# A change to a kernel

A Trainium2 kernel in raw Bass. Each change is traced through the code before it is run; then its result is given, and at the end why.

## The inputs

From the reference program:

~~~python
D_MODEL = 1024
BATCH = 1
SEQ = 512
DEPTH = 1
RET_HEADS = 4
RET_QK_DIM = 128
RET_V_DIM = 256
RET_CHUNK = 128
RET_QK_WIDTH = RET_HEADS * RET_QK_DIM
RET_V_WIDTH = RET_HEADS * RET_V_DIM
ROPE_BASE = 10000.0
SGU_GROUPS = 4
SGU_GROUP_DIM = 256
SGU_CHUNK = 128
SGU_WIDTH = SGU_GROUPS * SGU_GROUP_DIM
IN_WIDTHS = (RET_QK_WIDTH, RET_QK_WIDTH, RET_V_WIDTH, RET_V_WIDTH, SGU_WIDTH, SGU_WIDTH, D_MODEL, D_MODEL)
IN_WIDTH = 7168
IN_SPLITS = (512, 1024, 2048, 3072, 4096, 5120, 6144)
PEER_HEADS = 8
PEER_N_KEYS = 128
PEER_N_EXPERTS = PEER_N_KEYS * PEER_N_KEYS
PEER_KEY_DIM = 256
PEER_HALF = PEER_KEY_DIM // 2
PEER_TOPK = 16
PEER_TOKEN_BLOCK = 128
N_MOD = 6
EPS = 1e-6
_first_inputs = first_inputs
_narrow_inputs = first_inputs
CHUNK = 64
GDN_HEADS = 4
GDN_DK = 128
GDN_DV = 128
CONV_W = 4
GLA_HEADS = 4
GLA_DK = 64
GLA_DV = 128
GLA_RANK = 16
GLA_NORMALIZER = 16.0
HGRN_HEADS = 4
HGRN_EXPAND = 128
HGRN_DV = 128
LB_FLOOR = 1e-30
N_EXPERTS = 16
N_GROUPS = 4
def setup_inputs(seed=0):
    out = dict(first_inputs(seed))
    for name, value in second_inputs(seed + 1).items():
        if name != "x":
            out[name + "_2"] = value
    for name, value in third_inputs(seed + 2).items():
        if name != "x":
            out[name + "_3"] = value
    return out
def setup_inputs(seed=0):
    import zlib
    import numpy as np
    out = dict(_drawn_inputs(seed))
    spreads = {}
    factors = {}
    for name, (base, spread) in spreads.items():
        noise = np.random.default_rng([zlib.crc32(name.encode()), seed]).standard_normal(out[name].shape)
        drawn = base * np.exp(spread * noise) if base else spread * noise
        out[name] = __import__('jax').numpy.asarray(drawn.astype(out[name].dtype))
    for name, factor in factors.items():
        out[name] = (out[name] * factor).astype(out[name].dtype)
    return out
~~~

## The kernel

This version passes the check below. Parts that the changes do not touch are left out, as marked.

~~~python
from collections import namedtuple
from contextlib import ExitStack, contextmanager
from itertools import chain, count
import numpy as np
import concourse.bass as bass
from concourse import mybir
F32 = mybir.dt.float32
U32 = mybir.dt.uint32
F32R = mybir.dt.float32r
ACT = mybir.ActivationFunctionType
ALU = mybir.AluOpType
AX = mybir.AxisListType
# ... lines 13 to 74 left out
    start, core.splits = core.splits, min(end, 2 * len(core.plan))
# ... lines 76 to 80 left out
def split_piece(nc, core, dve, c, half, cols=PIECE):
# ... lines 82 to 127 left out
def project(nc, core, name, xT, runs, kt=KD, loads=(), beside=None, aside=None, after=None, deferred=False):
# ... lines 129 to 319 left out
def project_along(nc, core, name, xT, runs, banks, side, kt=KD):
# ... lines 321 to 436 left out
def copy_transposed(nc, core, act, nf, dst, transposed, copied=None):
# ... lines 438 to 447 left out
def transpose(nc, core, name, src, dst, nf=KD):
# ... lines 449 to 459 left out
def row_stats(nc, core, dve, src, mv, width, groups, first=0):
# ... lines 461 to 474 left out
def inverse_root(nc, core, pool, v, eps, ready, done, number=0):
    pool.wait_ge(ready, number + 1)
    nc.gpsimd.tensor_scalar(v, v, eps, None, ALU.add).then_inc(done, 1)
    pool.wait_ge(done, 2 * number + 1)
    nc.gpsimd.tensor_tensor(v, v, core.minus_half[:, 0:v.shape[1], :], ALU.pow).then_inc(done, 1)
def norm(nc, core, name, src, dst, dstT, eps, rms, gain, shift, rows=()):
    with stage(nc, name, "rows_loaded", "var_ready", "root_ready", "scaled_ready", "centred", "gained", "normed", "transposed", "copied") as (
            block, rows_loaded, var_ready, root_ready, scaled_ready, centred, gained, normed, transposed, copied):
        mv = core.mv[:, 0:NT, :]
        last_done = normed if shift is None else gained
        @block.gpsimd
        def _(pool):
            for step in range(NT + 2):
                if step < NT:
                    inverse_root(nc, core, pool, mv[:, step:step + 1, 1:2], eps, var_ready, root_ready, step)
# ... lines 490 to 538 left out
def closing(nc, core, name, src, yT, how, x, h, eps, rms, gain, shift, loads=(), rows=()):
# ... lines 540 to 546 left out
    mv = core.mv[:, 0:NT, :]
    with stage(nc, name, "loaded", "rows_loaded", "turned", "raised", "lowered", "summed", "var_ready", "root_ready", "cast", "normed", "transposed", "copied") as (
# ... lines 549 to 627 left out
        def _(pool):
            for t in range(NT):
                inverse_root(nc, core, pool, mv[:, t:t + 1, 1:2], eps, var_ready, root_ready, t)
# ... lines 631 to 798 left out
    n, s, H = p.n, p.s, RET_HEADS
# ... lines 800 to 973 left out
        mv = core.mv[:, 24 + i:25 + i, :]
# ... lines 975 to 1008 left out
    n, s, H = p.n, p.s, RET_HEADS
# ... lines 1010 to 1017 left out
            dve.wait_ge(p.rotary_loaded, 32)
        dve.wait_ge(*p.freed(1, i))
        heads, to = heads_of(p.a[:, i, :]), heads_of(core.h[:, t, :])
        cos = p.cosine[:, t, :].unsqueeze(1).to_broadcast([P, 2 * H, 64])
        sin = p.sine[:, t, :].unsqueeze(1).to_broadcast([P, 2 * H, 64])
        a = ra.rearrange("p (h f) -> p h f", f=64)
        b = rb.rearrange("p (h f) -> p h f", f=64)
        nc.vector.tensor_tensor(to[:, :, 0, :], heads[:, :, 0, :], cos, ALU.mult)
        nc.vector.tensor_tensor(to[:, :, 1, :], heads[:, :, 0, :], sin, ALU.mult)
        nc.vector.tensor_tensor(a, heads[:, :, 1, :], sin, ALU.mult)
        nc.vector.tensor_tensor(b, heads[:, :, 1, :], cos, ALU.mult)
        dve.drain()
        nc.vector.tensor_tensor(to[:, :, 0, :], to[:, :, 0, :], a, ALU.subtract)
        nc.vector.tensor_tensor(to[:, :, 1, :], to[:, :, 1, :], b, ALU.add).then_inc(s.rotated, 1)
        dve.drain()
        yield
    dve.wait_ge(s.decay_loaded, 16)
    for h in range(H):
        if h and not p.alone:
            dve.wait_ge(s.summed, h)
        for tile, known in p.score_order:
            dve.wait_ge(s.scored, H if p.alone else len(p.score_order) * h + known)
            nc.vector.scalar_tensor_tensor(p.shares(h, tile, None), p.scores(h, tile), RET_QK_DIM ** -0.5, p.decay(h, tile),
                                           ALU.mult, ALU.mult).then_inc(s.weighted, 1)
        yield
    dve.wait_ge(s.kept_y, H)
    part = lambda g: p.a[:, g // H, (g % H) * RET_DV:(g % H + 1) * RET_DV]
    row_stats(nc, core, dve, part, core.mv[:, 0:n * H, :], RET_DV, n * H)
    dve.drain().then_inc(s.var_ready, 1)
    yield
    dve.wait_ge(s.root_ready, 2)
    for i, t in enumerate(p.tiles):
        for g in range(H * i, H * (i + 1)):
            nc.vector.tensor_scalar(part(g), part(g), core.mv[:, g, 0:1], core.mv[:, g, 1:2], ALU.subtract, ALU.mult)
        dve.drain()
        dve.wait_ge(s.gained, i + 1)
        nc.vector.tensor_tensor(p.a[:, i, :], p.a[:, i, :], core.x[:, t, :], ALU.mult).then_inc(s.normed, 1)
        yield
    for i in range(n):
        dve.wait_ge(*p.freed(11, i))
        row_stats(nc, core, dve, lambda g: p.sv(i), core.mv[:, 16 + i:17 + i, :], D, 1, 12 + 2 * i)
        dve.drain().then_inc(s.var_ready, 1)
        yield
    dve.wait_ge(s.ln_loaded, 32)
    for i in range(n):
        dve.wait_ge(s.root_ready, 2 * (2 + i))
        nc.vector.tensor_scalar(p.sv(i), p.sv(i), core.mv[:, 16 + i, 0:1], core.mv[:, 16 + i, 1:2], ALU.subtract, ALU.mult)
        dve.drain()
        nc.vector.tensor_tensor(p.sv(i), p.sv(i), p.ln_gain, ALU.mult)
        dve.drain()
        nc.vector.tensor_tensor(p.sv(i), p.sv(i), p.ln_shift, ALU.add).then_inc(s.svnormed, 1)
        yield
    dve.wait_ge(p.mixer_b_loaded, 16)
    for i in range(n):
        dve.wait_ge(s.mixed, i + 1)
        dve.wait_ge(*p.freed(13, i))
        for g in range(SGU_GROUPS):
            at = slice(g * SGU_DIM, (g + 1) * SGU_DIM)
            done = nc.vector.scalar_tensor_tensor(p.c[:, i, at], p.mixed_at(i, g), p.mixer_b[:, g:g + 1], p.c[:, i, at], ALU.add, ALU.mult)
        done.then_inc(s.gated, 1)
        yield
    if p.spread_dve is not None:
        yield from p.spread_dve(dve)
    if p.alone:
        return
    for i in range(n):
        lower(CLOSED, i, 0)
        lower(CLOSED, i, 1)
        yield
def mixer_pool_side(nc, core, pool, p):
    n, s, H = p.n, p.s, RET_HEADS
    def mask():
        pool.wait_ge(s.mixer_loaded, 16)
        nc.gpsimd.affine_select(out=p.mixer, in_=p.mixer, compare_op=ALU.is_ge, fill=0.0, base=0,
                                pattern=[[0, SGU_GROUPS], [1, P]], channel_multiplier=-1).then_inc(s.masked, 1)
    if p.alone:
# ... lines 1094 to 1104 stand in the diff
    for i in range(n):
        inverse_root(nc, core, pool, core.mv[:, 16 + i:17 + i, 1:2], 1e-6, s.var_ready, s.root_ready, 1 + i)
        yield
    for i in range(n):
        inverse_root(nc, core, pool, core.mv[:, 24 + i:25 + i, 1:2], 1e-6, s.var_ready, s.root_ready, 1 + n + i)
        yield
WARMING = 4
def first_rows(nc, core, d, mod, c_col, gain, plain_hT, ada_ring, wide, ada_landed, piece_landed):
    ring = over(nc, core.hT_whole, "ada_ring", [P, SLOTS, ADA_LINE])
    rows = mod[:, 0:2, :].rearrange("p a f -> p (a f)")
    mv = core.mv[:, 0:NT, :]
    h = core.h
    chunks = mixer_chunks(d)
    turned = lambda n: plain_hT[:, n // 2, 0, n % 2 * 4:n % 2 * 4 + 4, :]
    with stage(nc, "entry", "zeroed", "c_loaded", "bias_loaded", "gain_loaded", "silu_done", "used", "multiplied", "summed", "shift_ready",
               "rest_loaded", "squared", "root_ready", "centred", "normed", "transposed", "copied", *[f"landed{n}" for n in range(SLOTS)], *[f"x_loaded{t}" for t in range(NT)]) as (
                block, zeroed, c_loaded, bias_loaded, gain_loaded, silu_done, used, multiplied, summed, shift_ready,
                rest_loaded, squared, root_ready, centred, normed, transposed, copied, *loads):
        landed, x_loaded = loads[0:SLOTS], loads[SLOTS:]
        @block.sync
        def _(sp):
            for k in range(KD):
                if 2 <= k < NT + 2:
                    sp.dma_start(core.x[:, k - 2, :], d["x"][0, (k - 2) * P:(k - 1) * P, :]).then_inc(x_loaded[k - 2], 16)
                if k >= SLOTS:
                    sp.wait_ge(used, k - SLOTS + 1)
                sp.dma_start(ring[:, k % SLOTS, :], ada_lines(d, 0, k)).then_inc(landed[k % SLOTS], 16)
            for q in range(WIDE_SLOTS):
                n, half = ALONE_PIECES[q]
                sp.dma_start(wide[q].rearrange("p (k n) -> p k n", k=KD // 2), chunks[n][half]).then_inc(piece_landed[q], 16)
                if q < ADA_SLOTS:
                    sp.dma_start(ada_ring[q], ada_lines(d, *LATER_LINES[q])).then_inc(ada_landed[q], 16)
        @block.gpsimd
        def _(pool):
            nc.gpsimd.memset(mod[:, 0:2, :], 0.0).then_inc(zeroed, 1)
            nc.gpsimd.memset(mod[:, 2:6, :], 0.0).then_inc(zeroed, 1)
            for t in range(NT):
                pool.wait_ge(squared, t + 1)
                nc.gpsimd.tensor_scalar(mv[:, t:t + 1, 1:2], mv[:, t:t + 1, 1:2], 1.0 / D, 1e-6, ALU.mult, ALU.add).then_inc(root_ready, 1)
                pool.wait_ge(root_ready, 2 * t + 1)
                nc.gpsimd.tensor_tensor(mv[:, t:t + 1, 1:2], mv[:, t:t + 1, 1:2], core.minus_half[:, 0:1, :], ALU.pow).then_inc(root_ready, 1)
        @block.scalar
        def _(act):
            act.dma_start(c_col[:], d["c_col"]).then_inc(c_loaded, 16)
            act.wait_ge(zeroed, 1)
            act.dma_start(rows[0:1, :], d["b_ada"][:, 0:ADA_LINE]).then_inc(bias_loaded, 16)
            act.dma_start(gain, d["norm1_g"][0, :].partition_broadcast(P)).then_inc(gain_loaded, 16)
            act.wait_ge(c_loaded, 16)
            nc.scalar.activation(c_col[:], c_col[:], ACT.Silu).then_inc(silu_done, 1)
            act.wait_ge(zeroed, 2)
            act.dma_start(mod[0:1, 2:6, :].rearrange("p a f -> p (a f)"), d["b_ada"][:, ADA_LINE:]).then_inc(rest_loaded, 16)
            for t in range(NT):
                act.wait_ge(root_ready, 2 * t + 2)
                nc.scalar.activation(h[:, t, :], core.x[:, t, :], ACT.Copy, scale=mv[:, t, 1:2]).then_inc(centred, 1)
            for q in range(2):
                act.wait_ge(summed, q + 3)
                nc.scalar.copy(mod[:, 0, q * BANK:(q + 1) * BANK], core.ps[:, q, :]).then_inc(shift_ready, 1)
            for n in range(2 * NT):
                act.wait_ge(transposed, n + 1)
                nc.scalar.copy(turned(n), transposed_view(core, n)).then_inc(copied, 1)
            act.wait_ge(rest_loaded, 16)
        @block.tensor
        def _(pe):
            for t in range(NT):
                pe.wait_ge(x_loaded[t], 16)
                for _ in range(WARMING):
                    nc.tensor.matmul(core.ps[:, 7, :], core.ones[:], core.x[:, t, 0:BANK], start=True, stop=True)
            for n, q in enumerate((2, 3, 0, 1)):
                pe.wait_ge(multiplied, n // 2 + 1)
                nc.tensor.matmul(core.ps[:, q, :], core.ones[:], rows[:, q * BANK:(q + 1) * BANK], start=True, stop=True).then_inc(summed, 1)
            for t in range(NT):
                pe.wait_ge(normed, t + 1)
                transpose_tile(nc, core, t, KD, h, transposed)
        @block.vector
        def _(dve):
            def line(k):
                dve.wait_ge(landed[k % SLOTS], 16 * (k // SLOTS + 1))
                add_lines(nc, dve, rows, ring[:, k % SLOTS, :], c_col[:, k:k + 1]).then_inc(used, 1)
            def measure(t):
                dve.wait_ge(x_loaded[t], 16)
                nc.vector.tensor_tensor_reduce(out=h[:, t, :], in0=core.x[:, t, :], in1=core.x[:, t, :], scale=1.0, scalar=0.0, op0=ALU.mult,
                                               op1=ALU.add, accum_out=mv[:, t, 1:2]).then_inc(squared, 1)
            dve.wait_ge(silu_done, 1)
            dve.wait_ge(bias_loaded, 16)
            for k in range(KD - 1):
                line(k)
                if 2 <= k < NT + 2:
                    measure(k - 2)
            k = KD - 1
            dve.wait_ge(landed[k % SLOTS], 16 * (k // SLOTS + 1))
            for q in (1, 0):
                at = slice(q * D, (q + 1) * D)
                add_lines(nc, dve, rows[:, at], ring[:, k % SLOTS, at], c_col[:, k:k + 1]).then_inc(multiplied, 1)
            dve.wait_ge(gain_loaded, 16)
            for q in range(2):
                dve.wait_ge(summed, q + 1)
                at = slice(q * BANK, (q + 1) * BANK)
                nc.vector.scalar_tensor_tensor(mod[:, 1, at], core.ps[:, 2 + q, :], 1.0, gain[:, at], ALU.add, ALU.mult)
            dve.drain()
            dve.wait_ge(shift_ready, 2)
            for t in range(NT):
                dve.wait_ge(centred, t + 1)
                nc.vector.tensor_tensor(h[:, t, :], h[:, t, :], mod[:, 1, :], ALU.mult)
                dve.drain()
                nc.vector.tensor_tensor(h[:, t, :], h[:, t, :], mod[:, 0, :], ALU.add).then_inc(normed, 1)
PEER_HEADS, PEER_KEYS, TOPK = 8, 128, 16
PICKS = PEER_HEADS * TOPK
PAIRS = 2 * PEER_HEADS
LOWEST = -3.0e38
UNITS = 4
UNIT_HEADS = PEER_HEADS // UNITS
# ... lines 1216 to 1225 stand in the diff
NORM_PICKS = (8, 24, 26, 28, 30, 34, 46)
ROOT_PICKS = (24, 40)
def slot_order():
    order = [(0, 1, 2, 5, 6, 7)[n % 6] for n in range(NARROW_PICKS)] + [3, 4]
    while len(order) < WIDE_PICKS:
        order.append(order[-8])
    last = lambda slot: max(n for n in range(len(order)) if order[n] == slot)
    while len(order) < HEAD_PICKS + 5:
        order.append(min(range(5), key=last))
    order += [8, 5, 6, 9, 7, 10, 11, 12]
    while len(order) < TOTAL_PICKS:
        order.append(order[-SLOTS_UV])
    return order[0:TOTAL_PICKS]
PICK_SIGNALS = ("key_scored", "copied", "read", "shifted", "raised", "routed", "shared", "dotted", "activated", "weighed", "taken", "steps_ready", "x_kept")
class Picks:
    def __init__(self, nc, buffers):
        self.expert, self.sub_s, self.sub_i, self.sub_f, self.top_i, self.digit, self.digit_f, self.key_f, self.steps, self.total, self.gates, self.score, self.weight = buffers
        self.signals = [nc.alloc_semaphore(f"pick_{s}") for s in PICK_SIGNALS]
        (self.key_scored, self.copied, self.read, self.shifted, self.raised, self.routed, self.shared,
         self.dotted, self.activated, self.weighed, self.taken, self.steps_ready, self.x_kept) = self.signals
        self.arrived = [nc.alloc_semaphore(f"pick_arrived{b}") for b in range(SLOTS_UV)]
        self.slot_of = slot_order()
        self.turn_of = turns_before(self.slot_of)
        self.last_of = previous_in(self.slot_of)
        self.issued = 0
    def early_end(self, slot):
        return max(n + 1 for n in range(EARLY_PICKS) if self.slot_of[n] == slot)
    def first_after(self, taken):
        return min(n for n in range(TOTAL_PICKS) if self.last_of[n] is not None and self.last_of[n] >= taken)
def route(nc, dve, k, m, values, spare_keys, sums, spare_sums):
    H, K, Q = UNIT_HEADS, TOPK, UNIT_PICKS
    t, j = divmod(m, UNITS)
    top = k.gates[:, t % 2, H * j:H * (j + 1), :]
    cand = sums.rearrange("p h (i j) -> p h i j", i=K)
    def key_digit(a, op, by):
        nc.vector.tensor_single_scalar(k.digit[:], k.top_i[:].rearrange("p h k -> p (h k)"), by, op)
        dve.drain()
        nc.vector.tensor_copy(k.digit_f[:], k.digit[:])
        yield
        dve.drain()
        hit = cand.rearrange("p h i j -> p (h i) j")
        ids = k.sub_f[:].rearrange("p (h a) k -> p h a k", a=2)
        nc.vector.tensor_tensor(hit, k.steps[:].unsqueeze(1).to_broadcast([P, Q, K]),
                                k.digit_f[:].unsqueeze(2).to_broadcast([P, Q, K]), ALU.is_equal)
        yield
        dve.drain()
        nc.vector.tensor_tensor(cand, cand, ids[:, :, a, :].unsqueeze(2).to_broadcast([P, H, K, K]), ALU.mult)
        yield
        dve.drain()
        nc.vector.tensor_reduce(k.key_f[:, a, :], hit, AX.X, ALU.add)
        yield
        dve.drain()
    dve.wait_ge(k.copied, m + 1)
    for g in range(UNIT_PAIRS + 1):
        if g < UNIT_PAIRS:
            nc.vector.max(k.sub_s[:, g, 0:8], values(g))
        if g:
            nc.vector.max_index(k.sub_i[:, g - 1, 0:8], k.sub_s[:, g - 1, 0:8], values(g - 1))
            nc.vector.match_replace(spare_keys[:, g - 1, :], k.sub_s[:, g - 1, 0:8], values(g - 1), LOWEST)
        yield
        dve.drain()
    for g in range(UNIT_PAIRS + 1):
        if g < UNIT_PAIRS:
            nc.vector.max(k.sub_s[:, g, 8:16], spare_keys[:, g, :])
        if g:
            nc.vector.max_index(k.sub_i[:, g - 1, 8:16], k.sub_s[:, g - 1, 8:16], spare_keys[:, g - 1, :])
        yield
        dve.drain()
    nc.vector.tensor_copy(k.sub_f[:], k.sub_i[:])
    half = k.sub_s[:].rearrange("p (h a) k -> p h a k", a=2)
    nc.vector.tensor_tensor(cand, half[:, :, 0, :].unsqueeze(3).to_broadcast([P, H, K, K]),
                            half[:, :, 1, :].unsqueeze(2).to_broadcast([P, H, K, K]), ALU.add)
    yield
    dve.drain().then_inc(k.read, 1)
    for h in range(H):
        nc.vector.max(top[:, h, 0:8], sums[:, h, :])
    yield
    dve.drain()
    for h in range(H):
        nc.vector.max_index(k.top_i[:, h, 0:8], top[:, h, 0:8], sums[:, h, :])
        nc.vector.match_replace(spare_sums[:, h, :], top[:, h, 0:8], sums[:, h, :], LOWEST)
        yield
    dve.drain()
    for h in range(H):
        nc.vector.max(top[:, h, 8:16], spare_sums[:, h, :])
    yield
    dve.drain()
    for h in range(H):
        nc.vector.max_index(k.top_i[:, h, 8:16], top[:, h, 8:16], spare_sums[:, h, :])
    yield
    dve.drain()
    nc.vector.tensor_tensor(top[:, :, 1:K], top[:, :, 1:K], top[:, :, 0:1].to_broadcast([P, H, K - 1]), ALU.subtract)
    dve.drain()
    nc.vector.memset(top[:, :, 0:1], 0.0).then_inc(k.shifted, 1)
    yield
    yield from key_digit(0, ALU.logical_shift_right, 4)
    yield from key_digit(1, ALU.bitwise_and, K - 1)
    nc.vector.scalar_tensor_tensor(k.expert[:, t, Q * j:Q * (j + 1)], k.key_f[:, 0, :], float(PEER_KEYS), k.key_f[:, 1, :],
                                   ALU.mult, ALU.add).then_inc(k.routed, 1)
    dve.wait_ge(k.raised, m + 1)
    nc.vector.tensor_reduce(k.total[:], top, AX.X, ALU.add)
    dve.drain()
    nc.vector.reciprocal(k.total[:], k.total[:])
    dve.drain()
    nc.vector.tensor_tensor(top, top, k.total[:].unsqueeze(2).to_broadcast([P, H, K]), ALU.mult).then_inc(k.shared, 1)
    yield
    dve.drain()
TO_SHIFTED, ROUTE_STEPS = 17, 26
def raise_scores(nc, act, k, m):
    t, j = divmod(m, UNITS)
    top = k.gates[:, t % 2, UNIT_HEADS * j:UNIT_HEADS * (j + 1), :]
    act.wait_ge(k.shifted, m + 1)
    nc.scalar.activation(top, top, ACT.Exp).then_inc(k.raised, 1)
def start_gather(nc, pool, k, rows, n):
    t, i = divmod(n, PICKS)
    nc.gpsimd.indirect_dma_start(
        out=k.slots[k.slot_of[n]], out_offset=None, in_=rows,
        in_offset=bass.IndirectOffsetOnAxis(ap=k.expert[:, t, i:i + 1], axis=0),
    ).then_inc(k.arrived[k.slot_of[n]], 16)
def dot_pick(nc, core, dve, k, n):
    t, i = divmod(n, PICKS)
    dve.wait_ge(k.arrived[k.slot_of[n]], 16 * (k.turn_of[n] + 1))
    u = k.slots[k.slot_of[n]][:, 0:D]
    nc.vector.tensor_tensor_reduce(out=u, in0=u, in1=core.h[:, t, :], scale=1.0, scalar=0.0, op0=ALU.mult, op1=ALU.add,
                                   accum_out=k.score[:, i:i + 1]).then_inc(k.dotted, 1)
def weigh_picks(nc, act, k, lo, hi):
    if lo == hi:
        return
    act.wait_ge(k.dotted, hi)
    nc.scalar.activation(k.weight[:, lo:hi], k.score[:, lo:hi], ACT.Gelu).then_inc(k.activated, hi - lo)
    act.wait_ge(k.activated, hi)
    act.wait_ge(k.shared, (hi - 1) // UNIT_PICKS + 1)
    for n in range(lo, hi):
        gate = k.gates[:, 0].rearrange("p h k -> p (h k)")[:, n:n + 1]
        nc.scalar.activation(k.weight[:, n:n + 1], k.weight[:, n:n + 1], ACT.Copy, scale=gate).then_inc(k.weighed, 1)
def add_pick(nc, core, dve, k, n):
    v, total, weight = k.slots[k.slot_of[n]][:, D:2 * D], core.x[:, 0, :], k.weight[:, n:n + 1]
    dve.wait_ge(k.weighed, n + 1)
    if n == 0:
        dve.wait_ge(k.x_kept, 16)
        nc.vector.tensor_scalar(total, v, weight, None, ALU.mult).then_inc(k.taken, 1)
    else:
        dve.drain()
        nc.vector.scalar_tensor_tensor(total, v, weight, total, ALU.mult, ALU.add).then_inc(k.taken, 1)
BESIDE_SIGNALS = ("rotary_loaded", "norm2_loaded", "keys_loaded", "mixer_b_loaded", "ada_used", "spread", "cleared", "gain_made", "rows_kept")
ALONE_AT = {"pe": [6, 7, 9, 9, 9, 9, 9, 9, 9, 14, 28, 31, 33, 33, 33, 34, 34, 34, 35, 35, 35, 38],
            "act": [6, 9, 9, 9, 9, 14, 31, 33, 33, 33, 34, 34, 34, 35, 35, 35, 38],
            "dve": [4, 7, 7, 7, 7, 9, 12, 24, 25, 29, 36]}
# ... lines 1374 to 1382 stand in the diff
    return REST_DOTS[q] - sum(REST_TAKEN[q])
def dots_between(q):
    return REST_DOTS[q] - REST_TAKEN[q][1]
def first_mixer(nc, core, d, mod, c_col, a, b, c, k, kept_rows, kept_x, by_tile, plain_hT, wide, landed, ada_ring, ada_landed, mixer_b, rows_uv):
    H = RET_HEADS
    room = core.tmp[:].rearrange("p a n -> p (a n)")
    kept_keys = room[:, 0:512].rearrange("p (h n) -> p h n", h=H)
    lines = LATER_LINES
    halves_of = lambda h: slice(4 * h, 4 * h + 4)
    chunks, queries = mixer_chunks(d), query_chunks(d)
    qT = over(nc, core.x, "alone_queries", [P, PAIRS, P], skip=D)
    keysT = k.slots[1].rearrange("p (g n) -> p g n", g=PAIRS)
    unit_scores = k.slots[3].rearrange("p (g n) -> p g n", g=PAIRS)
    spare_keys = k.slots[4][:, 0:512].rearrange("p (g n) -> p g n", g=UNIT_PAIRS)
    sums = k.slots[4][:, 512:1024].rearrange("p (h n) -> p h n", h=UNIT_HEADS)
    spare_sums = k.slots[4][:, 1024:1536].rearrange("p (h n) -> p h n", h=UNIT_HEADS)
    with stage(nc, "mixer", *[f"alone_{s}" for s in PASS_SIGNALS], *[f"rest_{s}" for s in PASS_SIGNALS], *BESIDE_SIGNALS) as (block, *sems):
        one = Pass(sems[0:len(PASS_SIGNALS)], (0,), ALONE_PIECES)
        two = Pass(sems[len(PASS_SIGNALS):2 * len(PASS_SIGNALS)], (1, 2, 3), REST_PIECES)
        rotary_loaded, norm2_loaded, keys_loaded, mixer_b_loaded, ada_used, spread, cleared, gain_made, rows_kept = sems[2 * len(PASS_SIGNALS):]
        for p in (one, two):
            p.a, p.c, p.values, p.mixer_b = a, c, b, mixer_b
            p.cosine = room[:, 1536:1792].rearrange("p (t f) -> p t f", t=NT)
            p.sine = room[:, 1792:2048].rearrange("p (t f) -> p t f", t=NT)
            p.rotary, p.rotary_loaded = (room[:, 512:1024], room[:, 1024:1536]), rotary_loaded
            p.mixer_b_loaded = mixer_b_loaded
            p.sv = lambda i: b[:, 1 + i, :]
            p.mixed_at = lambda i, g: core.ps[:, 3 + 2 * (i % 2) + g // 2, (g % 2) * SGU_DIM:(g % 2 + 1) * SGU_DIM]
        destination = lambda p, n, i: {0: a[:, i], 1: b[:, p.tiles[i]], 2: core.x[:, p.tiles[i]], 3: c[:, i], 5: b[:, 1 + i], 6: c[:, i], 7: core.x[:, p.tiles[i]]}[n]
        one.evacuated = lambda n, i: destination(one, n // 2, i)
        two.evacuated = lambda n, i: destination(two, n // 2, i)
        source = lambda p, family, i: (core.h[:, p.tiles[i]], a[:, i], c[:, i], a[:, i], core.h[:, p.tiles[i]])[family]
        one.turn_source = lambda family, i: source(one, family, i)
        two.turn_source = lambda family, i: source(two, family, i)
        one.slots, one.turns, one.at, one.before_pe = ALONE_SLOTS, turns_before(ALONE_SLOTS), ALONE_AT, None
        one.landed = [landed[n] for n in ALONE_SLOTS]
        first_yT, first_cT = over(nc, core.h, "alone_yT", [P, KD, P]), over(nc, c, "alone_cT", [P, KD, P])
        sources = {**{n: plain_hT[:, 0, 0] for n in range(16)}, 8: first_yT, 9: first_yT, 16: first_yT, 17: first_yT, 18: first_cT, 19: first_cT}
        one.x_of = lambda n, i, kk: sources[n][:, kk, :]
        one.weights = lambda q, k2: wide[ALONE_SLOTS[q]][:, k2 * BANK:(k2 + 1) * BANK]
        one.score_order = ((0, 1),)
        one.queries, one.keys = (lambda h, tile: first_cT[:, h, :]), (lambda h, tile: first_cT[:, H + h, :])
        one.scores = lambda h, tile: core.ps[:, 5, h * P:(h + 1) * P]
        one.shares = lambda h, tile, t: room[:, 512 + h * P:512 + (h + 1) * P]
        first_decay = over(nc, core.h, "alone_decay", [P, H, P], skip=D)
        one.decay = lambda h, tile: first_decay[:, h, :]
        one.retained = lambda h, i: core.ps[:, 3 + h // 2, (h % 2) * RET_DV:(h % 2 + 1) * RET_DV]
        one.kept_parts = lambda h: [(a[:, 0, h * RET_DV:(h + 1) * RET_DV], one.retained(h, 0))]
        one.kept_keys = kept_keys
        one.turned_high = lambda family, i, half: (first_cT, first_yT, first_yT, first_cT, plain_hT[:, 0, 1])[family][:, halves_of(half), :]
        one.mixer = over(nc, core.h, "alone_mixer", [P, SGU_GROUPS, P], skip=2 * D)[:]
        one.ln_gain, one.ln_shift = core.x[:, 3, :], core.h[:, 3, :]
        one.gate, one.shift, one.gain = mod[:, 2, :], mod[:, 3, :], mod[:, 4, :]
        one.products = (room[:, 512:1024], room[:, 1024:1536])
        two.at, two.spread_pe, two.spread_act, two.spread_dve = REST_AT, None, None, None
        two.slots = [q % 3 for q in range(2 * MIX_CHUNKS)]
        two.turns, two.landed = turns_before(two.slots), [landed[8 + slot] for slot in two.slots]
        tokens = (NT - 1) * P
        yT, mT, qkT = over(nc, core.h, "rest_yT", [P, KD, tokens], skip=D), over(nc, c, "rest_mT", [P, KD, tokens]), over(nc, c, "rest_qkT", [P, KD, tokens])
        at_tile = lambda buf, half, i: buf[:, halves_of(half), i * P:(i + 1) * P]
        def rest_x(n, i, kk):
            if n in (8, 9, 16, 17):
                return yT[:, kk, i * P:(i + 1) * P]
            if n in (18, 19):
                return mT[:, kk, i * P:(i + 1) * P]
            return plain_hT[:, 1 + i, 0, kk, :]
        two.x_of = rest_x
        two.ring = (wide[4], wide[5], wide[0])
        two.weights = lambda q, k2: two.ring[q % 3][:, k2 * BANK:(k2 + 1) * BANK]
        two.score_order = ((1, 1), (2, 2), (0, 4), (3, 4))
        past = lambda tile: max(tile, 1) - 1
        two.queries = lambda h, tile: qkT[:, h, past(tile) * P:]
        two.keys = lambda h, tile: qkT[:, H + h, past(tile) * P:(past(tile) + 1) * P] if tile else kept_keys[:, h, :]
        two.scores = lambda h, tile: (core.ps[:, 5, 0:384], core.ps[:, 6, 0:384], core.ps[:, 7, 0:256], core.ps[:, 5, 384:512])[tile]
        all_shares = room[:, 512:2048].rearrange("p (s n) -> p s n", s=NT)
        two.shares = lambda h, tile, t: all_shares[:, tile, 0:tokens - past(tile) * P] if t is None else all_shares[:, tile, (past(t) - past(tile)) * P:(past(t) - past(tile) + 1) * P]
# ... lines 1459 to 1628 left out
        def _(dve):
# ... lines 1630 to 1662 left out
            take(range(dots_before(2 * MIX_CHUNKS - 1), EARLY_PICKS), ())
# ... lines 1664 to 1668 left out
        def _(pool):
# ... lines 1670 to 1686 left out
            k.issued = k.first_after(EARLY_PICKS)
# ... lines 1688 to 1706 left out
    mv = core.mv[:, t, :]
# ... lines 1708 to 1760 left out
def peer(nc, core, d, mod, k, by_tile, wide, kept_rows, kept_x):
    H, K, Q = UNIT_HEADS, TOPK, UNIT_PICKS
# ... lines 1763 to 1767 left out
    with buffers(nc, qT=[P, PAIRS, tokens], keysT=[P, PAIRS, PEER_KEYS], scores_even=[P, PAIRS, PEER_KEYS]) as (qT, keysT, scores_even):
        with stage(nc, "peer", "keys_loaded", "evacuated", "projected", "cast", "weighted", "used_slot", "summed", "added", "rows_loaded", "second_loaded", "squared", "var_ready",
# ... lines 1770 to 1791 left out
            def _(pool):
                def gather(n):
# ... lines 1794 to 1796 left out
                    if slot > 4 and (before is None or before < EARLY_PICKS):
# ... lines 1798 to 1803 left out
                    elif before < HEAD_PICKS:
                        pool.wait_ge(k.taken, before + 1)
                    else:
                        pool.wait_ge(used_slot, before - HEAD_PICKS + 1)
# ... lines 1808 to 1817 left out
            def _(pe):
# ... lines 1819 to 1851 left out
                for t in range(NT):
# ... lines 1853 to 1858 left out
                    for i in range(0 if t else HEAD_PICKS, PICKS):
                        n = t * PICKS + i
                        pe.wait_ge(weighted, n - HEAD_PICKS + 1)
                        for q in range(2):
                            mm = nc.tensor.matmul(banks(t)[q], diagonal[:, n % DIAGONALS, :],
                                                  k.slots[k.slot_of[n]][:, D + q * BANK:D + (q + 1) * BANK], start=i == (0 if t else HEAD_PICKS), stop=i == PICKS - 1)
# ... lines 1865 to 1867 left out
            def _(dve):
                values_of = lambda m: lambda g: key_scores(m // UNITS)[:, UNIT_PAIRS * (m % UNITS) + g, :]
                router_of = lambda m: route(nc, dve, k, m, values_of(m), spare_keys, sums, spare_sums)
                def weigh(n):
                    t, i = divmod(n, PICKS)
                    dve.wait_ge(k.activated, n + 1)
                    if n >= HEAD_PICKS + DIAGONALS:
                        dve.wait_ge(used_slot, n - HEAD_PICKS - DIAGONALS + 1)
# ... lines 1876 to 1913 left out
                        nc.vector.scalar_tensor_tensor(h_rows, h_rows, mv[:, 1:2], shift, ALU.mult, ALU.add)
                split_first(nc, core, dve, start, first)
                routers = {m: router_of(m) for m in range(UNITS, NT * UNITS)}
                def head_adds(q):
                    for n in range(HEAD_DOTS[q - 1] if q else EARLY_PICKS, HEAD_DOTS[q]):
                        add_pick(nc, core, dve, k, n)
                for q, upto in enumerate(HEAD_DOTS):
                    if q < 6:
                        low_piece(nc, core, dve, first + 1 + q // 2, q % 2, cast, q + 1)
                    if q:
                        head_adds(q - 1)
                    for n in range(HEAD_DOTS[q - 1] if q else EARLY_PICKS, upto):
                        dot_pick(nc, core, dve, k, n)
                    advance(routers[UNITS], HEAD_ROUTE[q])
                head_adds(2 * UNITS - 1)
                for _ in routers[UNITS]:
                    pass
                for n in range(HEAD_PICKS, TOTAL_PICKS):
                    t, i = divmod(n, PICKS)
                    m = n // Q + LEAD
                    router = routers[m] if m < NT * UNITS else iter(())
                    dot_pick(nc, core, dve, k, n)
                    if n > HEAD_PICKS:
                        weigh(n - 1)
                    advance(router, 1 if t else 2)
                    if n % Q == Q - 1:
                        for _ in router:
                            pass
                    if t and i == 4:
                        add_experts(t - 1)
                    elif t and i in NORM_PICKS:
                        norm_step(t - 1, NORM_PICKS.index(i))
                weigh(TOTAL_PICKS - 1)
                add_experts(NT - 1)
            @block.scalar
            def _(act):
                def copy_scores(m, bank):
                    t, j = divmod(m, UNITS)
                    if t == 2:
                        act.wait_ge(projected, 1)
                    if t == 3:
                        act.wait_ge(k.read, m - 2 * UNITS + 1)
                    act.wait_ge(k.key_scored, m + 1)
                    nc.scalar.copy(key_scores(t)[:, UNIT_PAIRS * j:UNIT_PAIRS * (j + 1), :],
                                   core.ps[:, bank, :].rearrange("p (g n) -> p g n", g=UNIT_PAIRS)).then_inc(k.copied, 1)
                def activate(n):
                    i = n % PICKS
                    act.wait_ge(k.dotted, n + 1)
                    nc.scalar.activation(k.weight[:, i:i + 1], k.score[:, i:i + 1], ACT.Gelu).then_inc(k.activated, 1)
                def head_picks(q):
                    lo = HEAD_DOTS[q - 1] if q else EARLY_PICKS
                    weigh_picks(nc, act, k, lo, HEAD_DOTS[q])
                cast_piece(nc, core, act, first + 1, 0).then_inc(cast, 1)
                for j in range(UNITS):
                    head_picks(2 * j)
                    for f in range(4):
                        act.wait_ge(core.products, QUARTERS * (first + j) + f + 1)
                        nc.scalar.copy(qT[:, 4 * j + f, :], core.ps[:, f, 0:tokens]).then_inc(evacuated, 1)
                    if j < UNITS - 1:
                        cast_piece(nc, core, act, first + j + 1, 1).then_inc(cast, 1)
                    if j < UNITS - 2:
                        cast_piece(nc, core, act, first + j + 2, 0).then_inc(cast, 1)
                    if j:
                        copy_scores(UNITS + j - 1, 6 + (j - 1) % 2)
                    head_picks(2 * j + 1)
                copy_scores(2 * UNITS - 1, 7)
                raise_scores(nc, act, k, UNITS)
                for n in range(HEAD_PICKS, TOTAL_PICKS):
                    t, i = divmod(n, PICKS)
                    activate(n)
                    if n % Q == (RAISE_PICK if t else FIRST_RAISE) and UNITS < n // Q + LEAD < NT * UNITS:
                        raise_scores(nc, act, k, n // Q + LEAD)
                    if i == 2 and 1 <= t < NT - 1:
                        for j in range(UNITS):
                            copy_scores(UNITS * (t + 1) + j, j)
        leave(nc, core, first_g, gain, shift)
# ... lines 1990 to 1996 stand in the diff
                 key_f=[P, 2, UNIT_PICKS], steps=[P, TOPK], total=[P, UNIT_HEADS], gates=[P, 2, PEER_HEADS, TOPK], score=[P, PICKS], weight=[P, PICKS]) as (
            mod, c_col, fifth, mixer_b, *small):
        k = Picks(nc, small)
        in_mod, in_features = over(nc, mod, "slots_mod", [P, 3, 2 * D]), over(nc, core.hT_whole, "slots_first", [P, 2 * D])
        k.slots = [in_mod[:, 0], fifth[:], in_features[:], in_mod[:, 1], in_mod[:, 2]]
        by_tile = over(nc, core.hT_whole, "h_by_tile", [P, NT, 2, KD, P], F32R)
        plain_hT = over(nc, core.hT_whole, "h_plain", [P, NT, 2, KD, P])
        landed = [nc.alloc_semaphore(f"block_landed{n}") for n in range(11)]
        ada_landed = [nc.alloc_semaphore(f"ada_landed{n}") for n in range(ADA_SLOTS)]
        kept_rows = nc.dram_tensor("kept_rows", (1, 4, D), F32, kind="Internal").ap()
        kept_x = nc.dram_tensor("kept_x", (P, D), F32, kind="Internal").ap()
        with buffers(nc, a=[P, NT - 1, D], b=[P, NT, D], c=[P, NT - 1, D]) as (a, b, c):
            spare_a, spare_b, spare_c = a[:, 1:3, :], b[:, 2:4, :], c[:, 1:3, :]
            ada_ring = [spare.rearrange("p a n -> p (a n)") for spare in (spare_a, spare_c, spare_b)]
            wide = [over(nc, buf, "wide", [P, 2, PIECE])[:, half, :] for buf in (core.raw, core.high, core.low) for half in range(2)] + ada_ring[0:2]
            k.slots += [wide[1], wide[2], wide[3]]
            first_rows(nc, core, d, mod, c_col, core.row_a[:], plain_hT, ada_ring, wide, ada_landed, landed)
            first_mixer(nc, core, d, mod, c_col, a, b, c, k, kept_rows, kept_x, by_tile, plain_hT, wide, landed, ada_ring, ada_landed, mixer_b, d["peer_uv"])
        peer(nc, core, d, mod, k, by_tile, wide, kept_rows, kept_x)
        RETIRED.extend(k.signals + k.arrived + landed + ada_landed)
def plan_one(d):
    return [("peer_q", cut) for cut in query_chunks(d)]
STRIP = [0, 512, 896, 1152]
PACKED = 1280
def strip(buf, s, lo=0, hi=None):
    return buf[:, STRIP[s] + lo:STRIP[s] + (SEQ - s * P if hi is None else hi)]
def soft_maximum(nc, name, parts):
    with stage(nc, name, "shifted", "logged") as (block, shifted, logged):
        @block.vector
        def _(dve):
            for x, _, sign, bias, _, _ in parts:
                nc.vector.tensor_scalar(x, x, sign, bias, ALU.mult, ALU.add).then_inc(shifted, 1)
            for n, (x, tmp, _, _, a, _) in enumerate(parts):
                dve.wait_ge(logged, n + 1)
                nc.vector.scalar_tensor_tensor(x, x, a, tmp, ALU.max, ALU.add)
        @block.scalar
        def _(act):
            for n, (x, tmp, _, _, _, minus_a) in enumerate(parts):
                act.wait_ge(shifted, n + 1)
                nc.scalar.activation(tmp, x, ACT.Abs, bias=minus_a)
            act.drain()
            for x, tmp, *_ in parts:
                nc.scalar.activation(tmp, tmp, ACT.Exp, scale=-1.0)
            act.drain()
            for x, tmp, *_ in parts:
                nc.scalar.activation(tmp, tmp, ACT.Ln, bias=1.0).then_inc(logged, 1)
def load_rows(nc, name, loads, zeroed=()):
    with stage(nc, name, "loaded") as (block, loaded):
        @block.sync
        def _(sp):
            for dst, src in loads:
                sp.dma_start(dst, src).then_inc(loaded, 16)
            sp.wait_ge(loaded, 16 * len(loads))
        if zeroed:
            @block.gpsimd
            def _(pool):
                for z in zeroed:
                    nc.gpsimd.memset(z, 0.0)
def row_columns(nc, core, name, rows, cols, h):
    with stage(nc, name, "turned") as (block, turned):
        @block.tensor
        def _(pe):
            for n, row in enumerate(rows):
                for t in range(NT):
                    mm = nc.tensor.transpose(core.ps[:, n, t * h:(t + 1) * h], row[:, t * P:(t + 1) * P], core.ident[0:h, 0:h])
                mm.then_inc(turned, 1)
        @block.vector
        def _(dve):
            for n in range(len(rows)):
                dve.wait_ge(turned, n + 1)
                nc.vector.tensor_copy(cols[:, n, :, :].rearrange("p h t -> p t h"),
                                      core.ps[:, n, 0:NT * h].rearrange("p (t h) -> p t h", t=NT))
def gated_heads(nc, core, y, gate, gain, width, before=None):
    f = y.shape[2]
    heads = f // width
    n = NT * heads
    mv = core.mv[:, 0:n, :]
    def pool_part(pool, var_ready, root_ready):
        inverse_root(nc, core, pool, mv[:, :, 1:2], 1e-6, var_ready, root_ready)
# ... lines 2076 to 2112 left out
    H, N = GDN_HEADS, 2 * GDN_HEADS
# ... lines 2114 to 2448 left out
    H = GDN_HEADS
# ... lines 2450 to 2471 left out
def channel_decay(nc, core, name, units, v, o, masks, runs, tables, sums=None):
    H = len(units[0][0])
# ... lines 2474 to 2743 left out
    H = 4
# ... lines 2745 to 2788 left out
    H = 4
# ... lines 2790 to 2836 left out
def branch_features(nc, core, o, gate, gain, share, oT, squash_share, tables, loads, ahead, bound=None):
    heads = GDN_HEADS
    mv = core.mv[:, 0:NT * heads, :]
# ... lines 2840 to 2872 left out
    def pool_part(pool, loaded, squashed, var_ready, root_ready, normed, turned, copied, come, *more):
        inverse_root(nc, core, pool, mv[:, :, 1:2], 1e-6, var_ready, root_ready)
# ... lines 2875 to 3018 left out
    with buffers(nc, before=[P, P], resets=[P, NT, EXPERTS], order=[P, NT, EXPERTS], number=[P, EXPERTS], whole=([P, EXPERTS], U32),
                 tiles=[P, EXPERTS], base=[P, EXPERTS], place_f=[P, NT, EXPERTS], mine=[P, NT, EXPERTS], part=[P, NT, EXPERTS],
                 row_f=[P, NT, 2], slot_steps=[P, ROW_TILES], piece_steps=[P, PIECES], reached=[P, ROW_TILES, EXPERTS],
                 owner=[P, ROW_TILES]) as (
            before, resets, order, number, whole, tiles, base, place_f, mine, part, row_f, slot_steps, piece_steps, reached, owner), \
# ... lines 3024 to 3444 left out
def gated_features(nc, core, y, gate, func, gain, width, yT, before, measured, tables, loads):
    heads = D // width
    mv = core.mv[:, 0:NT * heads, :]
# ... lines 3448 to 3460 left out
    def pool_part(pool, loaded, squashed, var_ready, root_ready, normed, turned, copied, cleared):
        for q in range(2):
            inverse_root(nc, core, pool, mv[:, 2 * heads * q:2 * heads * (q + 1), 1:2], 1e-6, var_ready, root_ready, q)
# ... lines 3464 to 3573 left out
    H = M_HEADS
# ... lines 3575 to 3613 left out
    H, tiles = S_HEADS, 2 * KD
# ... lines 3615 to 3665 left out
def conv_ffn(nc, core, d, out):
# ... lines 3667 to 3677 left out
    mv = core.mv[:, 0:NT, :]
    with buffers(nc, taps=[P, 2, 3, FF_TILES], conv_bias=[P, 2, FF_TILES], hidden=[P, FF_TILES, SEQ], gate=[P, 2, 2, SEQ], low=([P, 8, SEQ], F32R)) as (
# ... lines 3680 to 3686 left out
        with stage(nc, "ffn", "loaded", "rows_loaded", "free0", "free1", "convolved", "activated", "hidden_split", "var_ready", "root_ready", "normed", "stored") as (
# ... lines 3688 to 3829 left out
            def _(pool):
                for t in range(NT):
                    inverse_root(nc, core, pool, mv[:, t:t + 1, 1:2], 1e-5, var_ready, root_ready, t)
# ... lines 3833 to 3866 left out
    core = Core()
    core.plan, core.loaded, core.taken, core.splits = plan_one(d) + plan_two(d) + plan_three(d), 0, 0, 0
    with ExitStack() as ctx:
        sb = lambda n, s, dt=F32: place(nc, ctx, n, s, dt)
        core.x = sb("x_tokens", [P, NT, D])
        core.h = sb("h_tokens", [P, NT, D])
        core.hT_whole = sb("h_features", [P, 2, KD, SEQ], F32R)
        core.hT = two_parts(core.hT_whole)
        core.raw = sb("ring_raw", [P, 2, PIECE])
        core.high = sb("ring_high", [P, 2, PIECE], F32R)
        core.low = sb("ring_low", [P, 2, PIECE], F32R)
        core.ident = sb("ident", [P, P])
        core.ones = sb("ones", [P, P])
        core.row_a = sb("row_a", [P, D])
        core.row_b = sb("row_b", [P, D])
        core.tmp = sb("evacuation_tmp", [P, NT, BANK])
        core.bn = sb("bn_parts", [P, 32, 6])
        core.mv = sb("mean_var", [P, 32, 2])
        core.minus_half = sb("minus_half", [P, 32, 1])
        core.ps = ctx.enter_context(nc.psum_tensor("psum", [P, 8, BANK], F32))
        sem = lambda n: ctx.enter_context(nc.semaphore(n))
        core.landed = [sem(f"piece_landed{h}") for h in range(2)]
        core.split = [sem(f"piece_split{h}") for h in range(2)]
        core.used = sem("half_used")
        core.products = sem("products")
# ... lines 3892 to 3901 left out
        core.causal = sb("causal", [P, P])
        core.one_row = sb("one_row", [16, SEQ])
        core.tile_row = sb("tile_row", [P, SEQ])
        core.moe_entries = nc.dram_tensor("moe_entries", (ROW_TILES * P, D), F32, kind="Internal").ap()
        core.moe_results = nc.dram_tensor("moe_results", (ROW_TILES * P, D), F32, kind="Internal").ap()
        core.entries_cleared = sem("entries_cleared")
        core.top_rows = nc.dram_tensor("top_rows", (M_HEADS, SEQ), F32, kind="Internal").ap()
        core.sum_rows = nc.dram_tensor("sum_rows", (S_HEADS, SEQ), F32, kind="Internal").ap()
        core.unit_rows = nc.dram_tensor("unit_rows", (2 * GDN_HEADS, SEQ), F32, kind="Internal").ap()
        core.gate_rows = nc.dram_tensor("gate_rows", (GDN_HEADS, SEQ), F32, kind="Internal").ap()
        core.kept_h = nc.dram_tensor("kept_h", (P, NT, D), F32, kind="Internal").ap()
        core.stash = {name: nc.dram_tensor(f"stash_{name}", (P, NT, BANK), F32, kind="Internal").ap() for name in STASHED}
        core.stage_rows = over(nc, core.row_a, "stage_rows", [P, NT, BANK])
# ... lines 3915 to 3986 left out
~~~

## The check

Each version is built for the chip and then run in the instruction-level simulator with its race detector on. The run must end, and the outputs must be finite and agree with the reference within bounds. A version can fail by a data race, a semaphore race, a deadlock, NaN or inf, wrong values, a read of memory that it has not written, or a refusal by the build. The simulator fills memory that was never written with NaN and refuses most reads of bytes that still belong to an earlier tile. The race detector takes semaphore waits and drains, with what follows from them, as order. Queue order serves between TensorE's matmuls and transposes, except in the row-tile case below; on another engine it does not order a compute instruction's write after an earlier compute instruction's read, whatever the distance. It also counts as data races, when nothing orders them, two engines on one PSUM bank and 32-partition quadrant, reads included; two matmuls from different row tiles of one tiling mode into one bank and quadrant; and two Pool instructions in which different Q7 cores both read or both write the same 16 partitions, the cores being counted from each operand's start partition. A wait on an engine's compute instruction covers its earlier compute instructions. Most reads of SBUF or PSUM bytes last written under another tensor's name are refused, padding included.

## Change 1, to the kernel above

~~~diff
--- before.py
+++ after.py
@@ -1094,11 +1094,11 @@
         mask()
         pool.wait_ge(s.gn_loaded, 16)
     for i, t in enumerate(p.tiles):
-        if i == 1 or n == 1:
-            inverse_root(nc, core, pool, core.mv[:, 0:n * H, 1:2], 1e-6, s.var_ready, s.root_ready, 0)
         pool.wait_ge(*p.freed(5, i))
         nc.gpsimd.tensor_tensor(core.x[:, t, :], core.x[:, t, :], core.row_a[:], ALU.mult).then_inc(s.gained, 1)
         yield
+    inverse_root(nc, core, pool, core.mv[:, 0:n * H, 1:2], 1e-6, s.var_ready, s.root_ready, 0)
+    yield
     if not p.alone:
         mask()
         yield
@@ -1216,10 +1216,10 @@
 UNIT_PAIRS = 2 * UNIT_HEADS
 UNIT_PICKS = PICKS // UNITS
 TOTAL_PICKS = NT * PICKS
-EARLY_PICKS = 98
-HEAD_PICKS = 114
+EARLY_PICKS = 93
+HEAD_PICKS = 109
 NARROW_PICKS = 44
-WIDE_PICKS = 91
+WIDE_PICKS = 86
 SLOTS_UV = 13
 DIAGONALS = 4
 LEAD = 2
@@ -1374,9 +1374,9 @@
 REST_AT = {"pe": [1, 16, 18, 20, 21, 26, 26, 29, 29, 32, 32, 35, 42, 44, 46, 77, 80, 86, 89, 91, 93, 104, 105, 106, 108, 109, 110],
            "act": [5, 6, 6, 9, 10, 11, 12, 14, 14, 15, 30, 30, 31, 35, 35, 35, 36, 36, 36],
            "dve": [4, 4, 5, 8, 9, 10, 11, 12, 13, 13, 14, 23, 24, 24, 24, 25, 26, 28, 28, 29],
-           "pool": [12, 12, 13, 18, 24, 24, 25]}
+           "pool": [12, 12, 12, 13, 18, 24, 24, 25]}
 REST_ROUTE = [7, 15, 23, 26, 26, 28, 35, 42, 47, 52, 57, 62, 62, 62, 65, 69, 76, 78]
-REST_TAKEN = [(0, 0)] * 2 + [(0, 1)] + [(1, 1), (1, 2)] * 5 + [(1, 2), (2, 1)] * 5 + [(1, 1), (1, 1), (1, 2), (1, 1), (1, 1), (1, 2), (1, 1)] + [(1, 2), (2, 1)] * 4 + [(1, 1), (0, 0)]
+REST_TAKEN = [(0, 0)] * 2 + [(0, 1)] + [(1, 1), (1, 2)] * 5 + [(1, 2), (2, 1)] * 5 + [(1, 1), (1, 1), (1, 2), (1, 1), (1, 1), (1, 2), (1, 1)] + [(1, 2), (2, 1)] * 3 + [(1, 1), (1, 1), (1, 0), (0, 0)]
 REST_DOTS = [sum(sum(taken) for taken in REST_TAKEN[0:q + 1]) for q in range(2 * MIX_CHUNKS)]
 REST_RAISE = {3: 1, 8: 2, 15: 3}
 def dots_before(q):
@@ -1990,7 +1990,7 @@
 HEAD_TAKEN = (2, 2, 2, 2, 2, 2, 2, 2)
 HEAD_DOTS = [EARLY_PICKS + sum(HEAD_TAKEN[0:q + 1]) for q in range(2 * UNITS)]
 HEAD_ROUTE = (0, 0, 0, 0, 4, 4, 4, 6)
-RAISE_PICK, FIRST_RAISE = 24, 26
+RAISE_PICK, FIRST_RAISE = 24, 24
 def block_one(nc, core, d):
     with buffers(nc, mod=[P, 6, D], c_col=[P, KD], fifth=[P, 2 * D], mixer_b=[P, SGU_GROUPS], expert=([P, NT, PICKS], U32), sub_s=[P, UNIT_PAIRS, TOPK],
                  sub_i=([P, UNIT_PAIRS, TOPK], U32), sub_f=[P, UNIT_PAIRS, TOPK], top_i=([P, UNIT_HEADS, TOPK], U32), digit=([P, UNIT_PICKS], U32), digit_f=[P, UNIT_PICKS],
~~~

### Trace

1. The diff, hunk by hunk.
 - `mixer_pool_side`: `inverse_root(..., 0)` on `core.mv[:, 0:n*H, 1:2]` moves behind the loop that multiplies `core.x[:, t, :]`, with its own `yield`. Semaphores: `var_ready`, `root_ready`, `gained`.
 - Constants: `EARLY_PICKS` 98 to 93, `HEAD_PICKS` 114 to 109, `WIDE_PICKS` 91 to 86. They feed `slot_order`, `first_after`, the gathers, dots and adds.
 - `REST_AT["pool"]`: seven entries become eight.
 - `REST_TAKEN`: the tail changes, which feeds `REST_DOTS`, `dots_before` and `dots_between`.
 - `FIRST_RAISE`: 26 to 24.

2. Pool order and yields. For the three-tile pass the old yields were 3 products, 1 mask, 3 roots at `16 + i`, then 3 roots at `24 + i`. Seven table entries covered the first seven. The new count before the `24 + i` loop is 3 + 1 + 1 + 3 = 8, and the table has eight entries: products at 12, 12, 12, root at 13, mask at 18, then 24, 24, 25. The table agrees with the generator.

3. Does the moved root create a cycle with `gained`? The DVE publishes `dve.drain().then_inc(s.var_ready, 1)` in its eighth step (entry 12). It then waits `dve.wait_ge(s.root_ready, 2)` and `dve.wait_ge(s.gained, i + 1)`. The Pool products wait only on `p.freed(5, i)`, the evacuated gate rows, and nothing printed makes those depend on `root_ready`. Numbering is unchanged: number 0 waits `var_ready >= 1` and `root_ready >= 1` and ends at 2. The next root, number 1, waits `var_ready >= 2`. For `n == 1` the same order holds. The Pool block that interleaves these steps with gathers is left out, so its position inside piece 13 cannot be checked. No printed line shows a cycle.

4. Slots with `WIDE_PICKS = 86`. Picks 0 to 43 cycle over 0,1,2,5,6,7; then 44 is slot 3 and 45 is slot 4. From 46 the period is 2,5,6,7,0,1,3,4, so picks 78 to 85 hold exactly that sequence. From 86 the least recently used of slots 0 to 4 is taken: 86→2, 87→0, 88→1, 89→3, 90→4, 91→2, 92→0, 93→1, 94→3, 95→4, 96→2, 97→0, 98→1. Hence `last_of[98] = 93`, and `first_after(93)` is 98. Picks 0 to 97 belong to the mixer stage and pick 98 is the first gather of `peer`.

5. `FIRST_RAISE`. In `peer`, `n` starts at 109 and `advance(router, 2)` runs per pick, so by n = 117 there are 18 advances, past `TO_SHIFTED` 17. The 26th, which meets the `raised` wait, comes at n = 121. ACT raises after `activate(120)` (120 % 32 = 24), which needs only `dotted` for pick 120. With 26, ACT would first need pick 122, beyond the DVE's stop. The value 24 therefore goes with a start of 109, and that suspicion closes.

6. Does `REST_TAKEN` still sum to `EARLY_PICKS`? Old list:
 - `[(0,0)]*2 + [(0,1)]` gives 1.
 - `[(1,1),(1,2)]*5` gives 25, running total 26.
 - `[(1,2),(2,1)]*5` gives 30, total 56.
 - The seven pairs give 2+2+3+2+2+3+2 = 16, total 72.
 - `[(1,2),(2,1)]*4` gives 24, total 96.
 - `(1,1),(0,0)` gives 2, total 98, over 40 entries.
 This equals the old `EARLY_PICKS` exactly.
 New list: 72, then `*3` gives 18, total 90, then `(1,1),(1,1),(1,0),(0,0)` gives 5, total 95. Entries: 30 + 6 + 4 = 40. The constant says 93. The tail lost three picks while the constant lost five.

7. Could the last call repair it? `take(range(dots_before(2 * MIX_CHUNKS - 1), EARLY_PICKS), ())` has `dots_before(39) = 95 - 0 = 95`, so it is `range(95, 93)`, empty. It cannot undo picks 93 and 94. The loop that calls `take` per piece is left out; the printed `REST_DOTS`, `dots_before` and `dots_between` contain no clamp to `EARLY_PICKS`. Taken as these tables give them, the mixer dots and adds picks 0 to 94. It leaves `dotted`, `activated`, `weighed` and `taken` at 95 if ACT's loop follows the same tables.

8. What does `peer` do with that? `HEAD_DOTS = [95, 97, ..., 109]`. For q = 0 the DVE runs `for n in range(EARLY_PICKS, upto)`, that is picks 93 and 94 again. `dot_pick(93)` waits `arrived`, already met, then writes slot 1's first D columns in place (`out=u`) and `score[:, 93:94]`, and raises `dotted` to 96.

9. What orders ACT against this? `head_picks(0)` calls `weigh_picks(..., 93, 95)`. It executes `act.wait_ge(k.dotted, 95)`, already true on entering the stage. ACT then reads `k.score[:, 93:95]` while the DVE rewrites those columns. No printed wait on either side separates them. The intended order was that 95 means pick 94's dot in this stage has finished.

10. Other accesses shifted by the same surplus. ACT waits `k.activated >= 95` after its Gelu, but the count was 95 before it. The following `Copy` activations therefore read `k.weight` with no completion wait on the Gelu that writes it. The Pool's gather of pick 98 has `before = 93`, so `pool.wait_ge(k.taken, 94)` is already met, and its DMA writes slot 1 while the repeated `dot_pick(93)` reads and writes that slot. Every later `dotted >= n + 1` is also met two picks early.

11. Do the values break too? The repeated dot multiplies an already multiplied `u` by `h`, and `head_adds(0)` covers `range(93, 95)`, adding those experts a second time. The result would be wrong even with a friendly schedule. The unordered accesses of steps 9 and 10 are met as soon as the `peer` stage starts, before any output is compared. A hang would need ACT's unseen mixer loop to stop at 93 while the DVE waits for `weighed >= 95`; no printed line shows that.

12. Weighing. The Pool reorder and `FIRST_RAISE` hold as far as printed lines go. The fault is the sum 95 against `EARLY_PICKS = 93`. It is met first as unordered accesses to `score`, `weight` and slot 1 in `peer`, with wrong values behind it. The forecast is a data race, with doubt left only by the omitted take loop.

Verdict before the run: it fails with a data race (chance of passing: 10 in 100).

### Result

The version failed with a data race.

~~~text
RaceCondition: Single-core race (core 0)
READ(weight_16) without proper synchronization with prior op WRITE(weight_16) which is Activation instruction #319, but this READ is only synchronized with Activation instructions through #317.
Prior Instruction I-10779 : ACT Activation out=[dt.float32@weight_16_set+93:[[128, 128], [1, 2]]] in=[dt.float32@score_15_set+93:[[128, 128], [1, 2]], 0, 1, 0] func=ActivationFunctionType.Gelu  update:S[pick_activated]+=2
Current Instruction I-10782 : ACT Activation wait:S[pick_shared]>=3 out=[dt.float32@weight_16_set+93:[[128, 128], [1, 1]]] in=[dt.float32@weight_16_set+93:[[128, 128], [1, 1]], 0, dt.float32@gates_14_set+93:[[256, 128], [1, 1]], 0] func=ActivationFunctionType.Copy  update:S[pick_weighed]++1
~~~

## Trying a fix

Steps 6 and 10 found it: Gelu #319 (I-10779) writes `weight` columns 93 and 94, and Copy I-10782 reads column 93, synchronized only through #317, because `activated` was already 95. `REST_TAKEN` must sum to 93; three agreeing constants stay, so its tail gives up two picks.

~~~diff
--- before.py
+++ after.py
@@ -1377,5 +1377,5 @@
            "pool": [12, 12, 12, 13, 18, 24, 24, 25]}
 REST_ROUTE = [7, 15, 23, 26, 26, 28, 35, 42, 47, 52, 57, 62, 62, 62, 65, 69, 76, 78]
-REST_TAKEN = [(0, 0)] * 2 + [(0, 1)] + [(1, 1), (1, 2)] * 5 + [(1, 2), (2, 1)] * 5 + [(1, 1), (1, 1), (1, 2), (1, 1), (1, 1), (1, 2), (1, 1)] + [(1, 2), (2, 1)] * 3 + [(1, 1), (1, 1), (1, 0), (0, 0)]
+REST_TAKEN = [(0, 0)] * 2 + [(0, 1)] + [(1, 1), (1, 2)] * 5 + [(1, 2), (2, 1)] * 5 + [(1, 1), (1, 1), (1, 2), (1, 1), (1, 1), (1, 2), (1, 1)] + [(1, 2), (2, 1)] * 3 + [(1, 1), (1, 0), (0, 0), (0, 0)]
 REST_DOTS = [sum(sum(taken) for taken in REST_TAKEN[0:q + 1]) for q in range(2 * MIX_CHUNKS)]
 REST_RAISE = {3: 1, 8: 2, 15: 3}
~~~

The list keeps 40 entries and sums to 90 + 3 = 93, so `HEAD_DOTS` becomes 95 to 109 from a true count of 93 and `peer` repeats no pick. Pick 89 still follows pick 84 of the preceding piece, as pick 95 followed 90 before. The left-out take, weighing and gather loops likely accept the empty piece, as they do the other (0, 0) entries. A fault in the moved Pool root or the slot deadlines could still show. Chance of passing: 85 in 100.

The patched version passed the check.

The pass confirms that a list summing to 93 closes the race and that the left-out loops, at which the forecast guessed, accept the extra empty piece; the version was not run on a chip. It cures the fault and adds no wait. It gives up two picks in the tail of `REST_TAKEN` and keeps every other hunk. No run tested a hunk alone, so none is proven alone.

## Why change 1 failed

The deciding rule comes from the message: queue order on ScalarE does not complete a write before a read. The wait on `activated` orders them if the count starts where `peer` starts; here it already stood at the 95 waited for, so it did not. Before the change both the sum and `EARLY_PICKS` were 98.

A chip would be harmed too. By the code, `head_adds(0)` adds picks 93 and 94 a second time, from products taken again or from rows that early gathers replaced; the sum is wrong either way (not run).

The trace in hindsight. The forecast was right. Steps 6 and 10 decided it, and both hold: the first found the surplus, the second named the reported pair.

The message settles the doubt in step 7: ACT's count did stand at 95, so the left-out mixer loop follows `REST_TAKEN` without a clamp. The hang that step 11 weighed needed ACT's loop to stop at 93, and it did not. The other results of the surplus are not in the message: the `score` race of step 9, the slot 1 gather of step 10 and the doubled experts of step 11. The patched version, with equal counts, has none of them. Its pass also supports the moved root in steps 2 and 3, where the interleaving lines were left out, and `FIRST_RAISE = 24` with the start of 109 that step 5 assumed.

To carry over. When a retuned schedule table and a constant describe the same count of work, sum the table by hand and compare it with the constant. A surplus lets a later stage's cumulative waits be met by the earlier stage's increments.
